# A change to a kernel

A Trainium2 kernel in raw Bass. Each change is traced through the code before it is run; then its result is given, and at the end why.

## The inputs

From the reference program:

~~~python
D_MODEL = 1024
BATCH = 1
SEQ = 256
DEPTH = 2
GRID_W = 64
CTX_LEN = 256
HEAD_DIM = 64
MIX_WIDTH = D_MODEL
N_MIX_HEADS = MIX_WIDTH // HEAD_DIM
N_DIR = 2
RET_HEADS = N_MIX_HEADS // 4
RET_WIDTH = RET_HEADS * HEAD_DIM
RET_CHUNK = 128
GDN_HEADS = N_MIX_HEADS // 4
GDN_WIDTH = GDN_HEADS * HEAD_DIM
GDN_CHUNK = 64
GDN_CONV = 5
SWA_HEADS = N_MIX_HEADS - RET_HEADS - GDN_HEADS
SWA_KV_HEADS = SWA_HEADS // 4
SWA_GROUP = SWA_HEADS // SWA_KV_HEADS
SWA_WIDTH = SWA_HEADS * HEAD_DIM
SWA_KV_WIDTH = SWA_KV_HEADS * HEAD_DIM
WINDOW = 128
ATTN_BLOCK = 128
ROPE_BASE = 10000.0
RET_COLS = 4 * RET_WIDTH
GDN_COLS = 4 * GDN_WIDTH + 2 * N_DIR * GDN_HEADS
SWA_COLS = SWA_WIDTH + 2 * SWA_KV_WIDTH
IN_COLS = RET_COLS + GDN_COLS + SWA_COLS
DENSE_FF = 2816
N_EXPERTS = 8
TOP_K = 2
EXPERT_FF = 3584
MOE_BLOCK = 128
N_DENSE_LAYERS = (DEPTH + 1) // 2
N_MOE_LAYERS = DEPTH // 2
EPS = 1e-6
kernel_name = 'hybrid_retention_deltanet_swa_moe_dit'
~~~

The reference program's inputs, by name, type and shape:

~~~text
x: float32 [1, 256, 1024]
c: float32 [1, 1024]
ctx: float32 [1, 256, 1024]
c_ctx: float32 [1024]
ada_w: float32 [2, 1024, 6144]
ada_b: float32 [2, 6144]
norm1_g: float32 [2, 1024]
w_in: float32 [2, 1024, 2832]
ret_decay: float32 [2, 2, 4]
ret_gn_g: float32 [2, 256]
gdn_conv_w: float32 [2, 5, 768]
gdn_a_log: float32 [2, 2, 4]
gdn_dt_bias: float32 [2, 2, 4]
gdn_norm_g: float32 [2, 64]
swa_sink: float32 [2, 8]
w_out: float32 [2, 1024, 1024]
norm2_g: float32 [2, 1024]
ffn_w1: float32 [1, 1024, 2816]
ffn_w3: float32 [1, 1024, 2816]
ffn_w2: float32 [1, 2816, 1024]
router_w: float32 [1, 1024, 8]
moe_w1: float32 [1, 8, 1024, 3584]
moe_w3: float32 [1, 8, 1024, 3584]
moe_w2: float32 [1, 8, 3584, 1024]
final_g: float32 [1024]
~~~

## The kernel

This version passes the check below. Parts that the changes do not touch are left out, as marked.

~~~python
from contextlib import ExitStack
import numpy as np
import concourse.bass as bass
from concourse import mybir
F32 = mybir.dt.float32
I32 = mybir.dt.int32
ALU = mybir.AluOpType
ACT = mybir.ActivationFunctionType
AX_X = mybir.AxisListType.X
P = 128
D = 1024
DT = D // P
CTX = 256
LAT = 256
TOK = CTX + LAT
# ... lines 16 to 19 left out
CHUNK = 64
# ... lines 21 to 24 left out
GROUP = 32
GROUPS = (3, 1, 4, 3, 3, 3, 3, 1)
BY_COUNT = (5, 0, 2, 3, 4, 1, 6)
SPILL = 5
# ... lines 29 to 34 stand in the diff
NEG = -1e30
SLOT = 4096
COND = 38
# ... lines 38 to 45 left out
CONST = {}
_at = 0
for _name, _n in (("ident", P), ("ones", P), ("eps", 1), ("expert", 8), ("token", 2), ("turn_at", 7), ("room", 8), ("fold", 8), ("centre", P), ("head2", 2), ("incl0", P), ("incl1", P), ("half0", 1),
                  ("half1", 1), ("neg0", CHUNK), ("neg1", CHUNK), ("eye", CHUNK), ("before", P), ("iota", P), ("same", P),
                  ("level", 6 * CHUNK), ("keep", 5 * CHUNK), ("tri", 2 * CHUNK), ("diff", 512), ("diag2", 512),
                  ("band", 512), ("cos", LAT), ("sin", LAT)):
    CONST[_name] = (_at, _n)
    _at += _n
NCONST = _at
# ... lines 55 to 59 left out
V_ADAB, V_N1, V_N2, V_CONV, V_RETG, V_FIN, V_GDNG, V_C, V_CC, NVEC = 0, 48, 56, 64, 94, 96, 104, 105, 113, 121
def const_table():
# ... lines 62 to 66 left out
    row, col = r[:, None], r[None, :]
    same = row // CHUNK == col // CHUNK
# ... lines 69 to 109 left out
class Ledger:
    def __init__(self, nc, ctx, known):
        self.nc, self.ctx, self.known = nc, ctx, known
        self.sems, self.count, self.at = {}, {}, {}
    def sem(self, name):
        if name not in self.sems:
            self.sems[name] = self.ctx.enter_context(self.nc.semaphore(name))
        return self.sems[name]
    def mark(self, name, key, n=1):
        self.count[name] = self.count.get(name, 0) + n
        assert (name, key) not in self.at, (name, key)
        self.at[name, key] = self.count[name]
        return self.sem(name), n
    def when(self, name, key):
        if self.known is None:
            return self.sem(name), 1
        return self.sem(name), self.known.at[name, key]
    def note(self, name, key, value):
        assert (name, key) not in self.at, (name, key)
        self.at[name, key] = value
    def noted(self, name, key, default):
        return self.at.get((name, key), default) if self.known is None else self.known.at[name, key]
def build(nc, A, out, ctab, known):
    ctx = ExitStack()
    with ctx:
        L = Ledger(nc, ctx, known)
        mark, when = L.mark, L.when
        def sb(name, n, dt=F32):
            return ctx.enter_context(nc.sbuf_tensor(name, [P, n], dt))
        ring = sb("ring", NSLOT * SLOT)
        xT = sb("xT", DT * TOK)[:, :].rearrange("p (k n) -> p k n", k=DT)
# ... lines 141 to 143 left out
        table = sb("table", NCONST)
        work = sb("work", 6192)
        gates = sb("gates", 2048)
# ... lines 147 to 151 left out
        one = sb("one", 1)
# ... lines 153 to 155 left out
        psum = [ctx.enter_context(nc.psum_tensor(f"bank{i}", [P, 512], F32)) for i in range(8)]
# ... lines 157 to 159 left out
        ident = const("ident")
# ... lines 161 to 170 left out
        carve.at = SLOT
# ... lines 172 to 180 left out
        carve.at = 0
# ... lines 182 to 290 left out
        def in_dst(i, m, n):
# ... lines 292 to 295 left out
            to = zgate if name == "gvz" else rgate if name == "rvg" else sq if name == "sq" else rqk
# ... lines 297 to 304 left out
        osb = work[:, 0:2048]
        yrow = work[:, 2048:3072]
        wpick = work[:, 3072:4096]
        spread = work[:, 4096:5120]
# ... lines 309 to 351 left out
        assert sm_at[0] <= 616, sm_at
# ... lines 353 to 361 left out
        less, cmp1, cmp2 = (rts(64).rearrange("p (e f) -> p e f", e=8) for _ in range(3))
        rank, over, nm1, wsum, place, intf = rts(8), rts(8), rts(2), rts(2), rts(24), rts(EXPERTS + SPILL)
        nm4, over2, at2, n_spill, n_spill2 = rts(SPILL), rts(8), rts(8), rts(1), rts(1)
# ... lines 365 to 371 stand in the diff
        decayed = tmpB[:, 256:512].rearrange("p (d i n) -> p d i n", d=2, i=2)
        vnew = tmpA[:, 0:256]
        BOTH = [(t, d) for t in range(TT) for d in range(2)]
        def step_decay(n):
            at = [2 * (4 * d + t) * 2 + 2 * c for d, (t, c) in enumerate(steps(d)[n] for d in range(2))]
            apart = at[1] - at[0]
            x = small[:, sdec_at + at[0]:sdec_at + at[0] + 2 * apart].rearrange("p (d x) -> p d x", d=2)
            return x[:, :, 0:2].unsqueeze(3).broadcast_to([P, 2, 2, HD])
        VEC = [vecT[:, l * P:(l + 1) * P] for l in range(2)]
        modv = [m[:, :].rearrange("p (m v) -> p m v", v=2) for m in mods]
# ... lines 382 to 395 left out
        for l in range(2):
# ... lines 397 to 416 left out
            if l == 0:
                s = 3
                for half, (f0, f1) in enumerate(FF_PARTS):
                    for f in range(f0, f1, 2):
                        v = kslot(s)
                        load(("up", f), s, [(v[:, :, 0:256], wtile(A["ffn_w1"][0], f * P, 256)),
                                            (v[:, :, 256:512], wtile(A["ffn_w3"][0], f * P, 256))])
                        s = 7 - s
                    n = f1 - f0
                    for p in range(DT // 2):
                        v = slot(s)[:, 0:n * 2 * P].rearrange("p (q n) -> p q n", q=n)
                        load(("down", half, p), s, [(v, A["ffn_w2"][0][f0 * P:f1 * P, p * 2 * P:(p + 1) * 2 * P].rearrange(
                            "(q p) n -> p q n", p=P))])
                        s = 7 - s
        phase_done = ctx.enter_context(nc.semaphore("phase_done"))
        AFTER_PHASE = {("up", 0): 2}
        SUMS_LEAVE = {("gqk", 1): "up_sums", ("gvz", 1): ("down_sums", 1), ("kvab", 1): ("down_sums", 0)}
        moe_used = ctx.enter_context(nc.semaphore("moe_used"))
        moe_piece_full = [ctx.enter_context(nc.semaphore(f"moe_piece_full{s}")) for s in range(PIECE_SEMS)]
# ... lines 436 to 447 stand in the diff
            order = []
            for c in chunks:
# ... lines 450 to 453 left out
        NPIECE = len(stream(WHOLE))
# ... lines 455 to 486 left out
        FIXED = len(fixed_order)
# ... lines 488 to 490 left out
        def is_static(u):
            return type(u) is int and u < STATIC
# ... lines 493 to 525 left out
        def multiplied_before(u):
            return per_item(u, lambda g, n: g * n, 4 * len(WHOLE))
# ... lines 528 to 531 left out
        def wait_up(eng, u, kind, i, g):
            G, cs = groups(u), chunks_of(u)
            if g == G - 1:
                eng.wait_ge(moe_used, done_at(u, kind, cs[i]))
            else:
                eng.wait_ge(moe_up_done, ups_before(u) + ((2 * i + (kind == "w3")) * (G - 1) + g + 1))
        def groups(u):
            return GROUPS[PLAN[u][0]] if is_static(u) else 4
# ... lines 540 to 542 left out
        def open_bank(pe, key, b):
            if uses[b]:
                pe.wait_ge(L.sem(f"bank_read{b}"), uses[b])
            uses[b] += 1
            L.note("bank", key, b)
            L.note("turn", key, uses[b])
            return psum[b]
# ... lines 550 to 556 left out
        def filled(key):
            return mark(f"bank_full{L.at['bank', key]}", key)
        def bank(key):
            return psum[L.noted("bank", key, 0)]
        def full(key):
            return when(f"bank_full{L.noted('bank', key, 0)}", key)
        def read(key):
            assert key not in was_read, key
            was_read.add(key)
            return L.sem(f"bank_read{L.noted('bank', key, 0)}"), 1
        def drained(key):
            return L.sem(f"bank_read{L.noted('bank', key, 0)}"), L.noted("turn", key, 1)
# ... lines 569 to 582 left out
        def _(sp):
# ... lines 584 to 588 left out
            for key, s, pieces in loads:
# ... lines 590 to 592 left out
                if s in held:
                    sp.wait_ge(*when(*L.noted("released", held[s], ("bank_full0", "-"))))
                if key in SUMS_LEAVE:
                    sp.wait_ge(*when(*L.noted("released", SUMS_LEAVE[key], ("bank_full0", "-"))))
                if key in AFTER_PHASE:
                    sp.wait_ge(phase_done, 4 * AFTER_PHASE[key])
                for i, (dst, src) in enumerate(pieces):
                    sp.dma_start(dst, src).then_inc(
# ... lines 601 to 603 left out
            def expert(u, e):
                first_item = type(u) is int and u == 0
# ... lines 606 to 610 left out
                for n, (kind, c, b) in order:
                    dst = memory(u, n)
                    if first_item and before_load(u, n) == 0:
                        if n == UNREAD[0]:
                            sp.wait_ge(*full(("u", 1, 3)))
                        elif n == 0:
                            for d in range(2):
                                sp.wait_ge(*full(("go", 1, d, steps(d)[7][0])))
                        s = fixed_place[n][1] % RING // SLOT
                        if s in held:
                            sp.wait_ge(*when(*L.noted("released", held[s], ("bank_full0", "-"))))
                    else:
                        if first_item and n == first_in_rows:
                            sp.wait_ge(rows_stored, 32)
                        sp.wait_ge(moe_used, before_load(u, n))
# ... lines 626 to 632 left out
                    sp.dma_start(dst, src).then_inc(piece_sem(u, n), 16)
# ... lines 634 to 636 left out
            assert sorted(2 * SLOT + base for base in (0, 8192, GDIR, GDIR + 8192)) == \
                sorted(fixed_place[n][1] % RING for n in UNREAD)
            first_in_rows = [place[0] for place in fixed_place].index(0)
            for u in range(STATIC):
                if u == 1:
                    sp.wait_ge(ints_ready, 1)
                i = column(u)
                expert(u, sp.value_load(ints[0:1, i:i + 1], min_val=0, max_val=EXPERTS - 1) if u else 0)
            n_over = sp.value_load(ints[0:1, 0:1], min_val=0, max_val=SPILL)
            with sp.Fori(0, SPILL) as o:
                with sp.If(o < n_over):
                    e = sp.value_load(ints[0:1, bass.ds(o + EXPERTS, 1)], min_val=0, max_val=EXPERTS - 1)
                    sp.wait_ge(moe_used, pieces_before(o + STATIC))
                    sp.dma_start(hrow, token_rows.rearrange("(t p) n -> p t n", p=P)).then_inc(rows_stored, 16)
# ... lines 651 to 659 stand in the diff
            ada_bank = [None]
            def product(key, banks=range(8)):
                banks = [b for b in banks if b != ada_bank[0]]
                rot[0] += 1
                return open_bank(pe, key, banks[rot[0] % len(banks)])
            def mm(o, w, x, start=True, stop=True):
                return nc.tensor.matmul(o, w, x, start=start, stop=stop)
            def turn(o, x, n=P):
                return nc.tensor.transpose(o, x, ident[0:n, 0:n])
            def turn_vectors(l):
                pe.wait_ge(*when(f"vec_in{l}", l))
                o = product(("vec", l))
                turn(o[:, 0:NVEC], vrows[0:NVEC, l * P:(l + 1) * P], NVEC).then_inc(*filled(("vec", l)))
# ... lines 673 to 1065 left out
            CHUNKS = (slice(0, CHUNK), slice(CHUNK, P))
            def delta(l):
# ... lines 1068 to 1115 left out
                eye = const("eye")
# ... lines 1117 to 1122 left out
                for p in range(2):
                    for crossed in (True, False):
                        for c, cs in enumerate(CHUNKS):
                            to = CHUNKS[1 - c] if crossed else cs
# ... lines 1127 to 1464 left out
            def phase_leave(last):
                pe.wait_ge(*full_here(last))
                pe.sem_inc(phase_done, 1)
# ... lines 1468 to 1470 left out
                return L.sem(f"bank_full{L.at['bank', key]}"), L.at[f"bank_full{L.at['bank', key]}", key]
# ... lines 1472 to 1542 left out
            def turn_fetched(u):
                n = GROUP * groups(u)
                pe.wait_ge(rows_fetched, 16 * u)
# ... lines 1546 to 1550 left out
            def index_sums():
                pe.wait_ge(index_picked, 2 * (EXPERTS - 1))
                for col in range(1, EXPERTS):
                    for t in range(2):
                        ins = mm(psum[7][:, col - 1:col], index_pick(col, t), const("token")[:, t:t + 1], t == 0, t == 1)
                ins.then_inc(index_summed, 1)
            def scatter(u):
                pe.wait_ge(moe_y_ready, u + 1)
                pe.wait_ge(moe_spread_ready, u + 1)
                G = groups(u)
                for g in range(G):
                    for half in range(2):
                        for j in range(4):
                            rows_of = slice(GROUP * j, GROUP * j + GROUP)
                            ins = mm(psum[4 + j][:, half * 256:(half + 1) * 256],
# ... lines 1566 to 1571 stand in the diff
                first_item = type(u) is int and u == 0
                order = {k: n for n, k in enumerate(stream(cs))}
                def piece(kind, c, b):
# ... lines 1575 to 1577 left out
                def up(kind, i, between={}):
                    c = cs[i]
                    n = STRIP[c]
                    for k in range(DT):
# ... lines 1582 to 1584 left out
                        for g in range(G):
                            if k == 0:
                                if kind == "w3" and G > 1:
                                    pe.wait_ge(moe_silu_ready, done0 + (i * G + g + 1))
                                elif i:
                                    pe.wait_ge(moe_hid_ready, done0 + ((i - 1) * G + g + 1))
# ... lines 1591 to 1598 left out
                        ins.then_inc(moe_used, 1)
                def down(i, between={}):
                    c = cs[i]
                    last = down_pieces(c) - 1
                    for b in range(last + 1):
                        if b in between:
                            between[b]()
                        if first_item and (i, b) == (0, 0):
                            pe.wait_ge(index_ready, 1)
                        w = piece("w2", c, b).rearrange("p (q n) -> p q n", q=2)
                        by_group = [(q, g) for g in range(G) for q in range(2)]
                        for q, g in by_group if b == 0 else sorted(by_group):
                            if (b, q) == (0, 0):
                                pe.wait_ge(moe_hidT_ready, done0 + (i * G + g + 1))
                            for s in range(4):
                                ins = mm(psum[6 + g // 2][GROUP * s:GROUP * (s + 1), g % 2 * 256:(g % 2 + 1) * 256],
                                         hid_turned(c, b, q, g),
                                         w[:, q, s * 256:(s + 1) * 256],
                                         (i, b, q) == (0, 0, 0) and g % 2 == 0,
# ... lines 1618 to 1624 stand in the diff
                        g, t = divmod(x, 2)
                        ins = turn(psum[4 + x // 4][:, x % 4 * P:(x % 4 + 1) * P],
                                   wpick[:, (t * 4 + g) * P:(t * 4 + g + 1) * P])
                    ins.then_inc(moe_spread, 1)
                def next_rows():
# ... lines 1630 to 1635 stand in the diff
                up("w3", 0)
                if first_item:
                    index_sums()
                if len(cs) == 2:
                    up("w1", 1)
                    up("w3", 1)
                    down(0, {6: turn_spread})
                    down(1, {0: next_rows})
# ... lines 1644 to 1672 stand in the diff
            def fn(o, i, f, **kw):
                return nc.scalar.activation(o, i, f, **kw)
            def preload_sqrt():
                step(fn(one[:, 0:1], eps, ACT.Sqrt))
            act.dma_start(table[:, 0:NEARLY], ctab[:, 0:NEARLY]).then_inc(*mark("early_in", 0, 16))
            def by_row(ap):
                return ap.rearrange("(r p) -> r p", p=P)
            def vectors(l):
                def vec(r, n, src, last=False):
                    act.dma_start(vrows[r:r + n, l * P:(l + 1) * P], src)\
                        .then_inc(*mark(f"vec_in{l}", l if last else (l, r), 16))
                vec(V_ADAB, 48, by_row(A["ada_b"][l]))
                vec(V_N1, 8, by_row(A["norm1_g"][l]))
                vec(V_N2, 8, by_row(A["norm2_g"][l]))
                vec(V_CONV, 30, A["gdn_conv_w"][l].rearrange("a (c p) -> (a c) p", p=P))
                vec(V_RETG, 2, by_row(A["ret_gn_g"][l]))
                vec(V_FIN, 8, by_row(A["final_g"]))
                for p in range(2):
                    act.dma_start(vrows[V_GDNG:V_GDNG + 1, l * P + p * HD:l * P + (p + 1) * HD],
                                  A["gdn_norm_g"][l:l + 1, :]).then_inc(*mark(f"vec_in{l}", (l, "g", p), 16))
# ... lines 1693 to 1695 left out
            for k in range(1, DT, 2):
                act.wait_ge(*full(("x", k)))
                fn(xT[:, k, :], bank(("x", k))[:, :], ACT.Copy).then_inc(*read(("x", k)))
# ... lines 1699 to 1712 left out
            def ada_rows(l, g):
# ... lines 1714 to 1716 left out
                fn(arow[:, :], bank(("ada", l, g))[:, :], ACT.Copy).then_inc(*read(("ada", l, g)))
            def norm(n, lo=0):
# ... lines 1719 to 1721 left out
                for k in range(DT - 2 if n == 2 else 0, DT):
# ... lines 1723 to 1726 left out
                    fn(squares(n)[:, k, lo:TOK], xT[:, k, lo:TOK], ACT.Square).then_inc(*mark("square", (n, k)))
# ... lines 1728 to 1749 left out
            def norm_by_half():
                ctx_cols, lat_cols = slice(0, CTX), slice(CTX, TOK)
                preload_sqrt()
                def square(k, cols, ready, name, at):
                    act.wait_ge(*ready)
                    fn(squares(1)[:, k, cols], xT[:, k, cols], ACT.Square).then_inc(*mark(name, at))
# ... lines 1756 to 1761 left out
                for k in range(4):
                    square(k, slice(0, TOK), drained(("wo", 0, k)), "square", (1, k))
# ... lines 1764 to 1767 left out
                fn(root[:, 0:2], bank(("ss_ctx", 1))[:, 0:2], ACT.Sqrt, bias=eps, scale=1.0 / D).then_inc(*read(("ss_ctx", 1)))
# ... lines 1769 to 1778 left out
                fn(first[0], bank(key)[:, 0:CTX], ACT.Copy).then_inc(*read(key))
# ... lines 1780 to 1865 left out
            def window(l):
# ... lines 1867 to 1883 left out
                for j in range(len(pairs) + LAG + 2):
# ... lines 1885 to 1889 left out
                    if j < len(pairs):
# ... lines 1891 to 1893 left out
                        for p in range(2):
# ... lines 1895 to 1898 left out
                            fn(prob(i, nk), bank(("sc", l, j, p))[:, 0:nk], ACT.Exp, scale=SCALE, bias=nmx[:, one_col],
                               accum_out=rsm[:, one_col]).then_inc(*read(("sc", l, j, p)))
# ... lines 1901 to 1955 left out
            def delta(l):
                def copy_out(key, dst, n=512):
                    act.wait_ge(*full(key))
                    fn(dst, bank(key)[:, 0:n], ACT.Copy).then_inc(*read(key))
                for t, d in BOTH:
                    key = ("kq", l, d, t)
                    act.wait_ge(*full(key))
                    fn(gKQ(d, t), bank(key)[:, :].rearrange("p (x n) -> p x n", x=2), ACT.Copy).then_inc(*read(key))
# ... lines 1964 to 1980 left out
                for p in range(2):
# ... lines 1982 to 1984 left out
                    fn(gCrossed(p), bank(key)[:, :].rearrange("p (t x) -> p t x", t=2), ACT.Copy).then_inc(*read(key))
                def first_sums(half, p):
# ... lines 1987 to 1989 left out
                    fn(gS(half, p), bank(key)[:, :], ACT.Copy).then_inc(*read(key))
# ... lines 1991 to 2014 left out
            def ffn():
                for half, (f0, f1) in enumerate(FF_PARTS):
                    for f in range(f0, f1, 2):
                        for w in range(2):
                            u = (f, w)
                            if f:
                                act.wait_ge(*full(("h1", u)))
                                act.wait_ge(*drained(("h2", (f - 2, w)) if f > f0 else ("y6", (0, 2 + w))))
                                fn(first[w], bank(("h1", u))[:, 0:CTX], ACT.Copy).then_inc(*read(("h1", u)))
# ... lines 2024 to 2028 left out
                    for p in range(DT // 2):
                        key = ("y1", (half, p))
                        if (half, p) != (1, DT // 2 - 1):
                            act.wait_ge(*full(key))
                            act.wait_ge(*drained(("y6", (half, p - 2)) if p >= 2 else ("h6", (f1 - 2, p))))
                            fn(first[p % 2], bank(key)[:, 0:CTX], ACT.Copy).then_inc(*read(key))
                        if half and p:
                            act.wait_ge(*when("down_done", (1, p - 1)))
                            for k in (2 * p - 2, 2 * p - 1):
                                fn(squares(2)[:, k, :], xT[:, k, :], ACT.Square).then_inc(*mark("square", (2, k)))
            def phase_leave():
                step(fn(one[:, 0:1], eps, ACT.Copy))
                settle()
                act.sem_inc(phase_done, 1)
            def phase_enter(k):
                act.wait_ge(phase_done, 4 * k)
            for l in range(2):
# ... lines 2046 to 2057 left out
                delta(l)
                delta_finish(l)
                if l == 0:
# ... lines 2061 to 2069 stand in the diff
                    norm(3, CTX)
                if l == 0:
                    ffn()
            for q in range(2):
                for t in range(2):
                    key = ("row", t, q)
                    act.wait_ge(*full(key))
                    fn(hrow[:, t, q * 512:(q + 1) * 512], bank(key)[:, :], ACT.Copy).then_inc(*read(key))
            for t in range(2):
                for q in range(2):
                    act.wait_ge(*drained(("row", t, q)))
                act.dma_start(token_rows[t * P:(t + 1) * P, :], hrow[:, t, :]).then_inc(rows_stored, 16)
# ... lines 2082 to 2086 left out
            fn(one[:, 0:1], eps, ACT.Copy).then_inc(*mark("route_exp", 0))
            def rows_out(u):
                n = GROUP * groups(u)
                for q in range(2):
                    act.wait_ge(moe_gathered, u * 2 + (q + 1))
                    fn(hg[:, 4 * q:4 * q + 4, 0:n], psum[q][:, :].rearrange("p (k n) -> p k n", k=4)[:, :, 0:n],
                       ACT.Copy).then_inc(moe_rows_ready, 1)
            def item(u):
                G, cs, done0 = groups(u), chunks_of(u), multiplied_before(u)
                def silu(i):
                    n = STRIP[cs[i]]
                    if i or not (type(u) is int and u == 0):
                        act.wait_ge(moe_hidT_ready, done0 + i * G)
                    for g in range(G):
                        wait_up(act, u, "w1", i, g)
                        fn(hid[:, g * STRIP[0]:g * STRIP[0] + n], up_bank(u, "w1", g)[:, 0:n], ACT.Silu).then_inc(moe_silu_ready, 1)
                def spread_out():
                    act.wait_ge(moe_spread, u + 1)
                    for at in range(0, G * 256, 512):
                        to = min(G * 256, at + 512)
                        ins = fn(spread[:, at:to], psum[4 + at // 512][:, 0:to - at], ACT.Copy)
                    ins.then_inc(moe_spread_ready, 1)
# ... lines 2109 to 2114 stand in the diff
            for u in range(STATIC):
                item(u)
            act.wait_ge(ints_ready, 1)
            n_over = act.value_load(ints[0:1, 0:1], min_val=0, max_val=SPILL)
            with act.Fori(0, SPILL) as o:
                with act.If(o < n_over):
# ... lines 2121 to 2136 stand in the diff
            step, settle = stepper(dve, "dve_step")
            def halves(lo):
                return ([(slice(0, CTX), 1)] if lo == 0 else []) + [(slice(CTX, TOK), 0)]
            v.memset(cond[:, :], 0.0).then_inc(*mark("cond_zero", 0))
            def vectors(l):
                dve.wait_ge(*full(("vec", l)))
                v.tensor_copy(VEC[l][:, 0:NVEC], bank(("vec", l))[:, 0:NVEC]).then_inc(*read(("vec", l)))
            for k in range(0, DT, 2):
                dve.wait_ge(*full(("x", k)))
                v.tensor_copy(xT[:, k, :], bank(("x", k))[:, :]).then_inc(*read(("x", k)))
            vectors(0)
            def ada(l, g):
# ... lines 2149 to 2151 left out
                ms = slice(16 * g, 16 * g + 16)
# ... lines 2153 to 2182 left out
            def norm(n, lo=0):
# ... lines 2184 to 2192 left out
                for k in range(DT):
                    last = k == DT - 1
# ... lines 2195 to 2203 left out
                dve.sem_inc(*read(key))
# ... lines 2205 to 2289 left out
            def in_pairs(lo, hi):
                for i in range(lo, hi):
# ... lines 2292 to 2295 left out
                    if name in ("sq", "rqk"):
                        pair_done(dve, i)
                        to, mkey = (sq, "sq_ready") if name == "sq" else (rqk, "rqk_ready")
# ... lines 2299 to 2775 left out
            def ffn():
# ... lines 2777 to 2780 left out
                for half, (f0, f1) in enumerate(FF_PARTS):
                    for f in range(f0, f1, 2):
                        pair = hid_pair(f - f0)
                        for w in range(2):
                            u = (f, w)
                            to = pair if w else gate
# ... lines 2787 to 2979 left out
            def picks(u):
                n = GROUP * groups(u)
                for t in range(2):
                    v.tensor_scalar(pick[:, t * P:t * P + n], const("iota")[:, 0:n],
                                    itemf[:, bass.ds(column(u) + t * (ITEMS + 1), 1)],
                                    itemf[:, bass.ds(column(u) + (2 + t) * (ITEMS + 1), 1)],
                                    ALU.is_equal, ALU.mult).then_inc(moe_picks, 1)
            def weighted_picks(u):
                G = groups(u)
                for t in range(2):
                    v.tensor_scalar(wpick[:, t * 512:t * 512 + G * P].rearrange("p (g j s) -> p g j s", g=G, j=4),
# ... lines 2991 to 2994 left out
                                    ALU.is_equal, ALU.mult).then_inc(moe_picks, 1)
            picks(0)
            step(v.reduce_max(nm1, lgts, AX_X))
            dve.wait_ge(moe_picks, 2)
            dve.sem_inc(moe_sel_ready, 1)
# ... lines 3000 to 3078 left out
            for t in range(2):
                step(v.tensor_tensor(items[:, t, 8:8 + SPILL], items[:, t, 8:8 + SPILL], nm4, ALU.subtract))
            step(v.memset(intf[:, 0:1], 0.0))
            settle()
            step(v.tensor_tensor(c1, which, intf[:, 0:8].unsqueeze(1).broadcast_to([P, SPILL, 8]), ALU.mult))
# ... lines 3084 to 3089 left out
            for col in range(1, EXPERTS):
                for t in range(2):
                    v.tensor_scalar(index_pick(col, t), const("iota"),
                                    itemf[:, bass.ds(col + t * (ITEMS + 1), 1)],
                                    itemf[:, bass.ds(col + (2 + t) * (ITEMS + 1), 1)],
# ... lines 3095 to 3101 stand in the diff
                                                 scalar=modv[1][:, 40 + k, 0:1], in1=xT[:, k, CTX:TOK],
                                                 op0=ALU.mult, op1=ALU.add)
                    if k % 2:
                        ins.then_inc(moe_added, 1)
            def item(u, deferred):
                G, cs, done0 = groups(u), chunks_of(u), multiplied_before(u)
                def multiply(i):
                    n = STRIP[cs[i]]
                    for g in range(G):
                        wait_up(dve, u, "w3", i, g)
                        dve.wait_ge(moe_silu_ready, done0 + (i * G + g + 1))
                        x = hid[:, g * STRIP[0]:g * STRIP[0] + n]
                        v.tensor_tensor(x, x, up_bank(u, "w3", g)[:, 0:n], ALU.mult).then_inc(moe_hid_ready, 1)
                        dve.wait_ge(moe_hid_ready, done0 + (i * G + g + 1))
                        for lo, hi, to in hid_blocks(cs[i], g):
                            for q in range(2):
                                ins = v.transpose(to[:, :, q, :], x[:, lo * HD:hi * HD].rearrange(
                                    "p (x r q) -> p x q r", r=GROUP, q=2)[:, :, q, :])
                        ins.then_inc(moe_hidT_ready, 1)
                def next_picks():
                    weighted_picks(u)
                    picks(u + 1)
                    dve.wait_ge(moe_picks, u * 4 + 6)
                    dve.sem_inc(moe_sel_ready, 1)
                if deferred:
                    add_rows(u - 1)
# ... lines 3128 to 3130 left out
                if type(u) is int and u == 0:
                    dve.wait_ge(index_summed, 1)
                    v.tensor_copy(moe_index[:, :], psum[7][:, 0:EXPERTS - 1]).then_inc(index_ready, 1)
                if len(cs) == 2:
# ... lines 3135 to 3140 stand in the diff
                    ins = v.tensor_copy(yrow[:, at:to], psum[6 + at // 512][:, 0:to - at])
# ... lines 3142 to 3157 stand in the diff
                v.tensor_tensor(final_root[:, t:t + 1], power[:, t, 0:1], power[:, t, 1:2], ALU.add)\
                    .then_inc(*mark("mean_square", t))
            for t in range(2):
                dve.wait_ge(*when("final_root", t))
# ... lines 3162 to 3173 stand in the diff
            step, settle = stepper(pool, "pool_step")
            def conv(l):
                pool.wait_ge(*(when("down_done", (1, DT // 2 - 1)) if l else full(("ss", 0))))
# ... lines 3177 to 3209 left out
            def phase_leave():
                step(g.memset(poolone[:, :], 0.0))
                settle()
                pool.sem_inc(phase_done, 1)
# ... lines 3214 to 3263 left out
            pool.wait_ge(rows_stored, 32)
            pool.wait_ge(index_ready, 1)
            for u in range(1, STATIC):
# ... lines 3267 to 3269 left out
                g.indirect_dma_start(fetched[0:n, :], None, token_rows,
                                     bass.IndirectOffsetOnAxis(ap=moe_index[0:n, col - 1:col], axis=0))\
                    .then_inc(rows_fetched, 16)
# ... lines 3273 to 3277 left out
def kernel(**inputs):
# ... lines 3279 to 3285 left out
    for _ in range(2):
        nc = _bacc.Bacc("TRN2", target_bir_lowering=False, num_devices=1)
        A = {n: nc.dram_tensor(f"in_{n}_dram", inputs[n].shape, _mybir.dt.float32, kind="ExternalInput").ap()
             for n in _INS}
        table = nc.dram_tensor("const_table", (P, NCONST), _mybir.dt.float32, kind="ExternalInput").ap()
# ... lines 3291 to 3294 left out
~~~

## The check

Each version is built for the chip and then run in the instruction-level simulator with its race detector on. The run must end, and the outputs must be finite and agree with the reference within bounds. A version can fail by a data race, a semaphore race, a deadlock, NaN or inf, wrong values, a read of memory that it has not written, or a refusal by the build. The simulator fills memory that was never written with NaN and refuses most reads of bytes that still belong to an earlier tile.

## Change 1, to the kernel above

~~~diff
--- before.py
+++ after.py
@@ -29,6 +29,8 @@
 WHOLE = (0, 1)
 PLAN = ((0, WHOLE), (7, (0,)), (3, WHOLE), (4, WHOLE), (5, WHOLE), (1, (1,)), (2, (0,)), (7, (1,)), (2, (1,)), (6, WHOLE), (1, (0,)))
 STATIC = len(PLAN)
+LAST = STATIC - 1
+ROWS_AT = 1
 ITEMS = EXPERTS + SPILL
 STRIP = (512, 384)
 FIRST_COL = (0, 4 * STRIP[0])
@@ -365,7 +367,14 @@
         itemf = small[:, 352:352 + 6 * (ITEMS + 1)]
         items = itemf.rearrange("p (i u) -> p i u", i=6)
         poolone = sb("poolone", 1)
-        final_gain = xT[:, 0:4, 0:CTX]
+        OUT_BANK = {(0, 0): 2, (0, 1): 3, (1, 0): 5, (1, 1): 0}
+        same_at, centre_at = CONST["same"][0], CONST["centre"][0]
+        gain_rows = (table[:, same_at:same_at + 512], table[:, centre_at:centre_at + 512])
+        gate_rows = table[:, same_at + 512:same_at + 768]
+        assert centre_at + 512 <= CONST["eye"][0] and same_at + 768 <= CONST["tri"][0]
+        assert GROUPS[PLAN[LAST][0]] == 1 and len(PLAN[LAST][1]) == 1 and GROUPS[PLAN[ROWS_AT][0]] == 1 and len(PLAN[ROWS_AT][1]) == 1
+        def x_rows(t, q):
+            return xT[:, 2 * (2 * t + q):2 * (2 * t + q) + 2, CTX:TOK]
         power = rt[:, 0:4].rearrange("p (t q) -> p t q", t=2)
         final_root, final_rstd = rt[:, 4:6], rt[:, 6:8]
         states = tmpB[:, 0:256].rearrange("p (d i n) -> p d i n", d=2, i=2)
@@ -436,12 +445,17 @@
         moe_up_done = ctx.enter_context(nc.semaphore("moe_up_done"))
         (moe_sel_ready, moe_gathered, moe_rows_ready, moe_spread, moe_spread_ready, moe_silu_ready,
          moe_hid_ready, moe_hidT_ready, moe_y_ready, moe_scattered, moe_added, ints_ready,
-         out_stored, moe_picks, rows_stored, index_picked, index_summed, index_ready, rows_fetched) = [
+         out_stored, moe_picks, rows_stored, index_picked, index_summed, index_ready, rows_fetched,
+         last_rows_made, last_rows_kept, row_tiles_done) = [
              ctx.enter_context(nc.semaphore(n)) for n in (
              "moe_sel_ready", "moe_gathered", "moe_rows_ready", "moe_spread", "moe_spread_ready",
              "moe_silu_ready", "moe_hid_ready", "moe_hidT_ready", "moe_y_ready",
              "moe_scattered", "moe_added", "ints_ready", "out_stored", "moe_picks",
-             "rows_stored", "index_picked", "index_summed", "index_ready", "rows_fetched")]
+             "rows_stored", "index_picked", "index_summed", "index_ready", "rows_fetched",
+             "last_rows_made", "last_rows_kept", "row_tiles_done")]
+        x_scattered = [ctx.enter_context(nc.semaphore(f"x_scattered{t}")) for t in range(2)]
+        def rounds_before(u):
+            return 0 if is_static(u) else (u - STATIC) * 28 + 4
         def down_pieces(c):
             return 8 if c == 0 else 6
         def stream(chunks):
@@ -651,9 +665,10 @@
                     expert(o + STATIC, e)
             for t in range(2):
                 for q in range(2):
-                    sp.wait_ge(*drained(("out", t, q)))
-                sp.dma_start(out[0, t * P:(t + 1) * P, :], osb[:, t * D:(t + 1) * D]).then_inc(out_stored, 16)
-            sp.wait_ge(out_stored, 32)
+                    sp.wait_ge(*when("out_row", (t, q)))
+                    at = t * D + q * 512
+                    sp.dma_start(out[0, t * P:(t + 1) * P, q * 512:(q + 1) * 512], osb[:, at:at + 512]).then_inc(out_stored, 16)
+            sp.wait_ge(out_stored, 64)
         @block.tensor
         def _(pe):
             rot = [0]
@@ -1566,6 +1581,46 @@
                                      yrow[rows_of, g * 256 + half * P:g * 256 + (half + 1) * P],
                                      spread[rows_of, g * 256:(g + 1) * 256], g == 0 and half == 0, g == G - 1 and half == 1)
                 ins.then_inc(moe_scattered, 1)
+            def gain_and_gate():
+                for q in range(2):
+                    for j in range(4):
+                        k = 4 * q + j
+                        ins = mm(psum[2 + q][:, j * P:(j + 1) * P], VEC[1][:, V_FIN + k:V_FIN + k + 1].to_broadcast([P, P]), ident,
+                                 j == 0, j == 3)
+                    ins.then_inc(last_rows_made, 1)
+                for k in range(DT):
+                    j, at = k // 2, k % 2 * P
+                    ins = mm(psum[5][GROUP * j:GROUP * (j + 1), at:at + P], modv[1][:, 40 + k, 0:1].to_broadcast([P, GROUP]), ident,
+                             k % 2 == 0, k % 2 == 1)
+                ins.then_inc(last_rows_made, 1)
+            def turn_x():
+                for (t, q), b in OUT_BANK.items():
+                    if b == 0:
+                        pe.wait_ge(moe_hid_ready, multiplied_before(LAST) + 1)
+                    for j in range(4):
+                        mm(psum[b][:, j * P:(j + 1) * P], xT[:, 4 * q + j, CTX + t * P:CTX + (t + 1) * P], ident, j == 0, False)
+            def scatter_rows(u):
+                again = not is_static(u)
+                if again:
+                    pe.wait_ge(moe_y_ready, (u - STATIC) * 2 + LAST + 4)
+                else:
+                    pe.wait_ge(moe_y_ready, u + 1)
+                pe.wait_ge(moe_spread_ready, u + 1)
+                G = groups(u)
+                if again:
+                    for (t, q), b in OUT_BANK.items():
+                        mm(psum[b][:, :].rearrange("p (a b) -> p a b", a=2), ident, x_rows(t, q), True, False)
+                for g in range(G):
+                    for turn_of in range(2):
+                        if g or turn_of:
+                            pe.wait_ge(row_tiles_done, rounds_before(u) + 4 * (2 * g + turn_of))
+                        for (t, q), b in OUT_BANK.items():
+                            j = 2 * q + (t + turn_of) % 2
+                            rows_of = slice(GROUP * j, GROUP * j + GROUP)
+                            last = (g, turn_of) == (G - 1, 1)
+                            mm(psum[b][:, j % 2 * 256:(j % 2 + 1) * 256],
+                               spread[rows_of, g * 256 + t * P:g * 256 + (t + 1) * P],
+                               yrow[rows_of, g * 256:(g + 1) * 256], False, last)                                .then_inc(x_scattered[t] if last else row_tiles_done, 1)
             def item(u, deferred):
                 G = groups(u)
                 cs, done0 = chunks_of(u), multiplied_before(u)
@@ -1618,7 +1673,7 @@
                                          (i, b, q) == (len(cs) - 1, last, 1) and (g % 2 == 1 or g == G - 1))
                         ins.then_inc(moe_used, 1)
                 def turn_spread():
-                    if not first_item:
+                    if is_static(u) and not first_item:
                         pe.wait_ge(moe_added, u * 4)
                     pe.wait_ge(moe_sel_ready, u + 2)
                     for x in range(2 * G):
@@ -1630,6 +1685,8 @@
                     if type(u) is int and u + 1 < STATIC:
                         pe.wait_ge(moe_hid_ready, done0 + (len(cs) - 1) * G + min(G, 2))
                         turn_fetched(u + 1)
+                if type(u) is int and u == ROWS_AT + 1:
+                    pe.wait_ge(last_rows_kept, 3)
                 up("w1", 0)
                 if deferred:
                     scatter(u - 1)
@@ -1644,29 +1701,26 @@
                 else:
                     turn_spread()
                     next_rows()
+                    if u == ROWS_AT:
+                        gain_and_gate()
+                    if u == LAST:
+                        turn_x()
                     down(0)
             pe.wait_ge(moe_sel_ready, 1)
             gather(0)
             for u in range(STATIC):
                 item(u, u > 0)
-            scatter(STATIC - 1)
+            scatter_rows(LAST)
             pe.wait_ge(ints_ready, 1)
             n_over = pe.value_load(ints[0:1, 0:1], min_val=0, max_val=SPILL)
             with pe.Fori(0, SPILL) as o:
                 with pe.If(o < n_over):
                     pe.wait_ge(moe_hid_ready, multiplied_before(o + STATIC))
                     pe.wait_ge(rows_stored, o * 16 + 48)
+                    pe.wait_ge(moe_added, o + 4 * LAST + 1)
                     gather(o + STATIC)
                     item(o + STATIC, False)
-                    scatter(o + STATIC)
-            for q in range(2):
-                pe.wait_ge(*when("final_rows", q))
-                for t in range(2):
-                    key = ("out", t, q)
-                    o = open_bank(pe, key, 2 * t + q)
-                    for j in range(4):
-                        ins = turn(o[:, j * P:(j + 1) * P], xT[:, 4 * q + j, CTX + t * P:CTX + (t + 1) * P])
-                    ins.then_inc(*filled(key))
+                    scatter_rows(o + STATIC)
         @block.scalar
         def _(act):
             step, settle = stepper(act, "act_step")
@@ -2061,9 +2115,6 @@
                     ada_rows(1, 2)
                 phase_leave()
                 phase_enter(2 * l + 2)
-                if l:
-                    act.dma_start(final_gain, A["final_g"].rearrange("(a b) -> a b", a=4).partition_broadcast(P))\
-                        .then_inc(*mark("gain_in", 0, 16))
                 if l == 0:
                     norm_by_half()
                 else:
@@ -2109,6 +2160,10 @@
                 for i in range(len(cs)):
                     silu(i)
                 spread_out()
+                if type(u) is int and u == ROWS_AT:
+                    for i, (to, bank_of, n) in enumerate(((gain_rows[0], 2, 512), (gain_rows[1], 3, 512), (gate_rows, 5, 256))):
+                        act.wait_ge(last_rows_made, i + 1)
+                        fn(to, psum[bank_of][:, 0:n], ACT.Copy).then_inc(last_rows_kept, 1)
                 if type(u) is int and u + 1 < STATIC:
                     rows_out(u + 1)
             rows_out(0)
@@ -2121,16 +2176,21 @@
                     rows_out(o + STATIC)
                     item(o + STATIC)
             preload_sqrt()
-            for q in range(2):
-                for t in range(2):
-                    key = ("out", t, q)
-                    act.wait_ge(*full(key))
-                    fn(gates[:, (2 * t + q) * 512:(2 * t + q + 1) * 512], bank(key)[:, :], ACT.Square,
-                       accum_out=power[:, t, q:q + 1]).then_inc(*mark("power", (t, q)))
-            for t in range(2):
+            def square_row(t, q):
+                if q == 0:
+                    act.wait_ge(x_scattered[t], n_over * 2 + 2)
+                fn(gates[:, (2 * t + q) * 512:(2 * t + q + 1) * 512], psum[OUT_BANK[t, q]][:, :], ACT.Square,
+                   accum_out=power[:, t, q:q + 1]).then_inc(*mark("power", (t, q)))
+            def root_row(t):
                 act.wait_ge(*when("mean_square", t))
                 fn(final_root[:, t:t + 1], final_root[:, t:t + 1], ACT.Sqrt, bias=eps, scale=1.0 / D)\
                     .then_inc(*mark("final_root", t))
+            square_row(0, 0)
+            square_row(0, 1)
+            square_row(1, 0)
+            root_row(0)
+            square_row(1, 1)
+            root_row(1)
         @block.vector
         def _(dve):
             v = nc.vector
@@ -3095,7 +3155,7 @@
                                     ALU.is_equal, ALU.mult).then_inc(index_picked, 1)
             def add_rows(u):
                 dve.wait_ge(moe_scattered, u + 1)
-                if not (type(u) is int and u == 0):
+                if u:
                     dve.wait_ge(moe_added, u * 4)
                 for k in range(DT):
                     ins = v.scalar_tensor_tensor(out=xT[:, k, CTX:TOK], in0=psum[4 + k // 2][:, k % 2 * LAT:(k % 2 + 1) * LAT],
@@ -3135,6 +3195,8 @@
                     next_picks()
                 for i in range(1, len(cs)):
                     multiply(i)
+                if not is_static(u) or u == LAST:
+                    return
                 dve.wait_ge(moe_used, pieces_before(u) + len(stream(cs)))
                 for at in range(0, G * 256, 512):
                     to = min(G * 256, at + 512)
@@ -3142,16 +3204,24 @@
                 ins.then_inc(moe_y_ready, 1)
             for u in range(STATIC):
                 item(u, u > 0)
-            add_rows(STATIC - 1)
+            def gated_rows(overs):
+                dve.wait_ge(moe_used, overs * NPIECE + FIXED)
+                v.tensor_tensor(yrow[:, 0:256], psum[6][:, 0:256], gate_rows, ALU.mult).then_inc(moe_y_ready, 1)
+                v.tensor_tensor(yrow[:, 256:512], psum[6][:, 256:512], gate_rows, ALU.mult)
+                v.tensor_tensor(yrow[:, 512:1024].rearrange("p (g n) -> p g n", g=2), psum[7][:, :].rearrange("p (g n) -> p g n", g=2),
+                                gate_rows.unsqueeze(1).broadcast_to([P, 2, 256]), ALU.mult).then_inc(moe_y_ready, 1)
             n_over = dve.value_load(ints[0:1, 0:1], min_val=0, max_val=SPILL)
+            dve.wait_ge(last_rows_kept, 3)
             with dve.Fori(0, SPILL) as o:
                 with dve.If(o < n_over):
+                    gated_rows(o)
+                    for t in range(2):
+                        dve.wait_ge(x_scattered[t], o * 2 + 2)
+                    for (t, q), b in OUT_BANK.items():
+                        ins = v.tensor_copy(x_rows(t, q), psum[b][:, :].rearrange("p (a b) -> p a b", a=2))
+                    ins.then_inc(moe_added, 1)
                     item(o + STATIC, False)
-                    add_rows(o + STATIC)
-            for q in range(2):
-                dve.wait_ge(moe_added, n_over * 4 + 4 * STATIC - 2 + 2 * q)
-                dve.sem_inc(*mark("final_rows", q))
-            dve.wait_ge(*when("gain_in", 0))
+            gated_rows(n_over)
             for t in range(2):
                 for q in range(2):
                     dve.wait_ge(*when("power", (t, q)))
@@ -3162,12 +3232,9 @@
                 step(v.reciprocal(final_rstd[:, t:t + 1], final_root[:, t:t + 1]))
                 settle()
                 for q in range(2):
-                    key = ("out", t, q)
-                    dve.wait_ge(*full(key))
-                    v.scalar_tensor_tensor(out=osb[:, t * D + q * 512:t * D + (q + 1) * 512].rearrange("p (a b) -> p a b", a=2),
-                                           in0=bank(key)[:, :].rearrange("p (a b) -> p a b", a=2),
-                                           scalar=final_rstd[:, t:t + 1], in1=final_gain[:, 2 * q:2 * q + 2, :],
-                                           op0=ALU.mult, op1=ALU.mult).then_inc(*read(key))
+                    v.scalar_tensor_tensor(out=osb[:, t * D + q * 512:t * D + (q + 1) * 512], in0=psum[OUT_BANK[t, q]][:, :],
+                                           scalar=final_rstd[:, t:t + 1], in1=gain_rows[q],
+                                           op0=ALU.mult, op1=ALU.mult).then_inc(*mark("out_row", (t, q)))
         @block.gpsimd
         def _(pool):
             g = nc.gpsimd
~~~

### Trace

1. Hunks in order.
 - Constants `LAST = 10`, `ROWS_AT = 1`.
 - `final_gain` (in `xT`) gives way to `gain_rows`, `gate_rows` over `table`, `OUT_BANK` (banks 2, 3, 5, 0) and `x_rows` over `xT[:, :, CTX:TOK]`.
 - New semaphores `last_rows_made`, `last_rows_kept`, `row_tiles_done`, `x_scattered[2]`; `rounds_before`.
 - SP stores four half rows on `out_row`, and waits for 64.
 - PE gains `gain_and_gate`, `turn_x`, `scatter_rows`; `turn_spread` drops its `moe_added` wait for spill items; the `("out", t, q)` transposes go.
 - ACT drops the `gain_in` DMA, copies three banks into `table`, and squares out of `OUT_BANK`.
 - DVE: the last and spill items return before the `yrow` copy; `gated_rows` replaces it; spill trips copy banks to `x_rows`; the output reads `OUT_BANK`.

2. Do the `table` ranges destroy live constants? Summing CONST: centre 290, head2 418, incl0 420, incl1 548, half0 676, neg0 678, neg1 742, eye 806, before 870, iota 998, same 1126, level 1254, keep 1638, tri 1958. `gain_rows[1]` is 290..802, below eye. `gain_rows[0]` is 1126..1638 and `gate_rows` 1638..1894, below tri. ident, token and iota, which the printed item code reads, stay intact. The overwritten masks belong to names the printed item code does not read; routing lines are left out, but they precede item 1. ACT writes only after `last_rows_made`, which PE raises late in item 1.

3. Contents of these rows. `mm(..., VEC[1][:, V_FIN+k].to_broadcast([P, P]), ident)` gives out[m, n] = sum over p of fin[p]·I[p, n] = fin[k*128+n]: k = 4q+j lands at bank 2+q, column j*128. That is the right gain, and `V_FIN` columns are filled by `vec(V_FIN, 8, ...)`. For the gate, k = 0..7 goes to rows 32*(k//2), columns (k%2)*128. Row block s thus holds gate[s*256 + c], and `down` writes column block s at partitions 32s. The layouts agree. `first_mm` falls on even k, once per quadrant, and the PSUM page makes zero regions per quadrant, so the four quadrants do not disturb each other.

4. Are banks 2, 3, 5 free at `gain_and_gate`? Item 1 has G=1 and one chunk. `next_rows` has waited `moe_hid_ready` at done0+1, so both of its up products were read. Item 0's were read before `moe_hidT_ready`, which `down` waited for. Bank 5: `turn_spread(1)` waited `moe_added` 4, so `add_rows(0)` is over; `turn_spread(1)` itself writes x = 0, 1, bank 4 only. Afterwards PE waits `last_rows_kept` 3 at the start of item 2. ACT needs `last_rows_made` 1, 2, 3, all raised before that wait, then goes to `rows_out(2)`. No cycle.

5. `turn_x` at u = 10. `turn_spread` waited `moe_added` >= 40; `add_rows(0..9)` give 4 each, 40, so `xT` is final. `mm(psum[b], xT slice, ident)` yields token rows; j=0 starts the bank, j=1..3 find clear bits and overwrite. Bank 5 was released by the same 40, and `spread_out(10)` reads bank 4 only. Bank 0 waits `moe_hid_ready` for item 10. Banks 2 and 3 have no wait: could w3 of a G=1 item be there? `up_bank` is left out. The absence of a silu wait for G=1 says w1 and w3 differ; nothing printed places w3 in 2 or 3.

6. `scatter_rows(10)`: `moe_y_ready` is 10 from items 0..9, since item 10 returns early; the first product of `gated_rows(0)` makes 11. PE waits 11 and reads `yrow[rows, 0:256]`, exactly that product's output. The other two products write `yrow[256:1024]`, which PE does not read with G=1; the former reader `scatter(9)` ended before `moe_scattered` 10. `moe_spread_ready` 11 comes from `spread_out(10)`.

7. Do those extra products read unwritten PSUM? They take `psum[6][:, 256:512]` and all of `psum[7]`. `scatter(9)` wrote banks 4..7 whole (both halves of 256). Item 10's `down` start clears bits of bank 6 only; the PSUM page says cleared bits leave the data readable. Finite stale values, never consumed.

8. Row tiles. Round 0: j = 0, 2, 1, 3 in banks 2, 3, 5, 0. Round 1: j = 1, 3, 0, 2. The PSUM page forbids two different row tiles in one bank at once; round 1 waits `row_tiles_done` 4, which round 0's four matmuls supply. Within a round the banks are distinct. Output columns j%2*256 in bank q hold D block j = 2q + j%2, as `x` is laid out. The product is spreadᵀ·yrow, tokens by columns, accumulating with start False on bits set by `turn_x`. Right values.

9. Spill trips. G=4 gives 8 rounds, 7 non-last, 28 counts; `rounds_before` = 28o+4, where 4 is item 10's. DVE trip 0: `gated_rows(0)`, wait `x_scattered` 2, four copies, `moe_added` 41; PE waits o+41. Trip 1: gated at FIXED+NPIECE gives `moe_y_ready` 14 = 0*2+10+4; `x_scattered` 4 = 1*2+2; `moe_added` 42. Trip 4 waits 45, reached by the fifth copy. Banks 4 and 5 are free for `turn_spread`, so the dropped wait is covered by o+41. `scatter_rows` restarts each bank with ident times `x_rows`, and bank 5's `spread_out` read precedes `moe_spread_ready`. These full-array writes are followed without a wait by a 32-row tile in the same bank. The TensorE page gives program-order completion, and the PSUM warning is about different row tiles of one tiling mode. A small doubt, and only when n_over > 0.

10. Tail. ACT: power (0,0), (0,1), (1,0), then root 0 after `mean_square` 0, which needs only powers 1 and 2; power (1,1), then root 1. DVE needs powers 3, 4, then `final_root`. Nothing circular. `square_row(1,1)` rides on the (1,0) wait, and `x_scattered[1]` at 2 covers both q. DVE reads bank (t, q) only after `final_root` t, hence after ACT's reads of it; the other t is in other banks. `gate_rows` and `gain_rows` are read after `last_rows_kept` 3.

11. Operand legality: each DVE op has one PSUM input; matmul outputs are at most 512 fp32; the zero-step stationary operands are SBUF, K=128. Stores: `out_row` marks 1..4 in the order SP waits, and four DMAs make 64. `gain_in` and `final_rows` lost both setter and waiter. The asserts hold: GROUPS[1] = GROUPS[7] = 1 with one chunk each.

12. Weighing: nothing found fails. The riskiest access is `turn_x` into banks 2, 3, 5 beside item 10's up work; bank 5 is closed by `pe.wait_ge(moe_added, u * 4)`, and bank 0 by `pe.wait_ge(moe_hid_ready, multiplied_before(LAST) + 1)`. The residual risk is the unseen `up_bank`, then a left-out reader of the overwritten `table` columns. The forecast is a pass.

Verdict before the run: it passes the check (chance of passing: 76 in 100).

### Result

The version passed the check. It also gave the right result on a Trainium2 chip.

## Why change 1 passed

A near version failed with a data race:

~~~text
PsumBankConflict: PSUM bank conflict (core 0): PE WRITE(bank2) and the earlier PE WRITE(bank2) both use PSUM bank 2, partitions 0-31, and nothing orders them: the earlier instruction is PE instruction #10048 and engine PE is only synchronized with PE instructions through #10047. PSUM collision: two Tensor Engine matmuls from different row tiles (stationary operands at SBUF partitions 0 and 32, tiling mode 32x128) write the same PSUM bank quadrant (partitions 0-127 and 0-127) without ordering. The PE array runs different row tiles of one tiling mode concurrently; on trn2 this is NRT error 1004 (PSUM_COLLISION) at 4 or more fp32 columns per matmul and silently wrong sums at 1-2 columns.
[cut]
~~~

From that version to this one (the hunks that bear on the fault; 5 others are left out):

~~~diff
--- before.py
+++ after.py
@@ -447,5 +447,5 @@
          moe_hid_ready, moe_hidT_ready, moe_y_ready, moe_scattered, moe_added, ints_ready,
          out_stored, moe_picks, rows_stored, index_picked, index_summed, index_ready, rows_fetched,
-         last_rows_made, last_rows_kept, moe_y_rest, x_rows_kept, x_scattered) = [
+         last_rows_made, last_rows_kept, row_tiles_done) = [
              ctx.enter_context(nc.semaphore(n)) for n in (
              "moe_sel_ready", "moe_gathered", "moe_rows_ready", "moe_spread", "moe_spread_ready",
@@ -453,5 +453,8 @@
              "moe_scattered", "moe_added", "ints_ready", "out_stored", "moe_picks",
              "rows_stored", "index_picked", "index_summed", "index_ready", "rows_fetched",
-             "last_rows_made", "last_rows_kept", "moe_y_rest", "x_rows_kept", "x_scattered")]
+             "last_rows_made", "last_rows_kept", "row_tiles_done")]
+        x_scattered = [ctx.enter_context(nc.semaphore(f"x_scattered{t}")) for t in range(2)]
+        def rounds_before(u):
+            return 0 if is_static(u) else (u - STATIC) * 28 + 4
         def down_pieces(c):
             return 8 if c == 0 else 6
@@ -1600,21 +1603,23 @@
                 again = not is_static(u)
                 if again:
-                    pe.wait_ge(moe_y_rest, u - STATIC + 2)
+                    pe.wait_ge(moe_y_ready, (u - STATIC) * 2 + LAST + 4)
                 else:
                     pe.wait_ge(moe_y_ready, u + 1)
                 pe.wait_ge(moe_spread_ready, u + 1)
                 G = groups(u)
-                for t in range(2):
-                    for q in range(2):
-                        o = psum[OUT_BANK[t, q]]
-                        if again:
-                            mm(o[:, :].rearrange("p (a b) -> p a b", a=2), ident, x_rows(t, q), True, False)
-                        for g in range(G):
-                            for j in (2 * q, 2 * q + 1):
-                                rows_of = slice(GROUP * j, GROUP * j + GROUP)
-                                ins = mm(o[:, j % 2 * 256:(j % 2 + 1) * 256],
-                                         spread[rows_of, g * 256 + t * P:g * 256 + (t + 1) * P],
-                                         yrow[rows_of, g * 256:(g + 1) * 256], False, g == G - 1 and j % 2 == 1)
-                    ins.then_inc(x_scattered, 1)
+                if again:
+                    for (t, q), b in OUT_BANK.items():
+                        mm(psum[b][:, :].rearrange("p (a b) -> p a b", a=2), ident, x_rows(t, q), True, False)
+                for g in range(G):
+                    for turn_of in range(2):
+                        if g or turn_of:
+                            pe.wait_ge(row_tiles_done, rounds_before(u) + 4 * (2 * g + turn_of))
+                        for (t, q), b in OUT_BANK.items():
+                            j = 2 * q + (t + turn_of) % 2
+                            rows_of = slice(GROUP * j, GROUP * j + GROUP)
+                            last = (g, turn_of) == (G - 1, 1)
+                            mm(psum[b][:, j % 2 * 256:(j % 2 + 1) * 256],
+                               spread[rows_of, g * 256 + t * P:g * 256 + (t + 1) * P],
+                               yrow[rows_of, g * 256:(g + 1) * 256], False, last)                                .then_inc(x_scattered[t] if last else row_tiles_done, 1)
             def item(u, deferred):
                 G = groups(u)
~~~

The easiest break is in `scatter_rows`. Each output bank receives two 32-row tiles: `j` 0 and 1 for q=0, `j` 2 and 3 for q=1. The deciding rule, in the PSUM page and in the message, is that different row tiles of one tiling mode may not write one bank quadrant at once; PE program order does not prevent it.

This version goes in rounds. With `j = 2 * q + (t + turn_of) % 2`, round 0 puts row tiles 0, 2, 1, 3 into banks 2, 3, 5, 0, and round 1 puts 1, 3, 0, 2 there. Within a round every bank has a single tile. Between rounds stands `pe.wait_ge(row_tiles_done, rounds_before(u) + 4 * (2 * g + turn_of))`. For the last planned item it waits for 4, which the four matmuls of round 0 supply on completion.

The near version ran `for j in (2 * q, 2 * q + 1)` into the same `o` with no wait between. For t=0, q=0 that is bank 2 with `j` 0 and 1, so stationary operands start at partitions 0 and 32. The message names exactly these, on PE WRITE(bank2) against the earlier PE WRITE(bank2). It adds that the chip would give error 1004 or wrong sums. The near version on a chip: not run.

The trace in hindsight. The forecast was right. Step 8 decided it: its tile and bank lists and the wait for 4 recount correctly, and the near version fails exactly where that wait is missing. Step 12 ranked `turn_x` as riskiest, while the near run broke in `scatter_rows`. Step 5 rested on the left-out `up_bank` and inferred from a missing silu wait only that w1 and w3 use different banks; the pass shows no conflict there in this run. Step 2 leaned on left-out routing readers of `table`; this version's correct outputs, in the simulator and on the chip, answer that for these inputs. Step 9's counts (28o+4, 14, 45) recount correctly, but its doubt about a full-array write before a 32-row tile in spill trips stays open, since whether `n_over` exceeds 0 is not printed.

To carry over. When matmuls of one tiling mode with stationary operands at different 32-partition starts accumulate into one PSUM bank quadrant, list the row tile and bank of each, and look for a completion wait or an explicit drain between any two different tiles in the same bank; PE issue order is not enough.
